# A change to a kernel

A Trainium2 kernel in raw Bass. Each change is traced through the code before it is run; then its result is given, and at the end why.

## The inputs

From the reference program:

~~~python
D_MODEL = 1024
BATCH = 1
SEQ = 256
DEPTH = 2
CTX_LEN = 256
GRID_W = 64
N_MIXERS = 2
N_HEADS = 8
HEAD_DIM = 64
V_DIM = 2 * HEAD_DIM
QK_WIDTH = N_HEADS * 2 * HEAD_DIM
V_WIDTH = N_HEADS * V_DIM
ROPE_THETA = 10000.0
ROPE_PAIRS = HEAD_DIM // 4
N_FOURIER_GROUPS = 4
FOURIER_GROUP = D_MODEL // N_FOURIER_GROUPS
D_FF = 2816
N_MOD = 9
Q_BLOCK = 128
EPS = 1e-6
N_ATTN_LAYERS = (DEPTH + N_MIXERS - 1) // N_MIXERS
N_FOURIER_LAYERS = DEPTH // N_MIXERS
DEPTH_2 = 1
CHUNK = 64
SB_BLOCK = 128
SB_HEADS = 8
SB_HEAD_DIM = 64
SB_WIDTH = SB_HEADS * SB_HEAD_DIM
RET_HEADS = 8
RET_QK_DIM = 64
RET_V_DIM = 128
RET_QK_WIDTH = RET_HEADS * RET_QK_DIM
RET_V_WIDTH = RET_HEADS * RET_V_DIM
IN_COLS = 3 * SB_WIDTH + 2 * RET_QK_WIDTH + 2 * RET_V_WIDTH
N_BRANCHES = 2
ROPE_BASE = 10000.0
N_GROUPS = 4
EXPERTS_PER_GROUP = 4
N_EXPERTS = N_GROUPS * EXPERTS_PER_GROUP
TOP_K_IN_GROUP = 2
D_FF_EXPERT = 512
_drawn_inputs = setup_inputs
def setup_inputs(seed=0):
    out = dict(first_inputs(seed))
    for name, value in second_inputs(seed + 1).items():
        if name != "x":
            out[name + "_2"] = value
    return out
def setup_inputs(seed=0):
    import zlib
    import numpy as np
    out = dict(_drawn_inputs(seed))
    spreads = {}
    factors = {'attn_q_g': 3.68,
     'attn_k_g': 4.026,
     'attn_lam_q1': 3.816,
     'attn_lam_k1': 5.071,
     'attn_lam_q2': 3.929,
     'attn_lam_k2': 8.0,
     'norm_mix_g_2': 2.679,
     'b_gate_2': 6.304,
     'ret_norm_g_2': 5.062,
     'norm_ffn_g_2': 3.184,
     'b_group_router_2': 4.149,
     'b_expert_router_2': 4.061,
     'norm_final_g_2': 2.841}
    for name, (base, spread) in spreads.items():
        noise = np.random.default_rng([zlib.crc32(name.encode()), seed]).standard_normal(out[name].shape)
        drawn = base * np.exp(spread * noise) if base else spread * noise
        out[name] = __import__('jax').numpy.asarray(drawn.astype(out[name].dtype))
    for name, factor in factors.items():
        out[name] = (out[name] * factor).astype(out[name].dtype)
    return out
~~~

## The kernel

This version passes the check below. Parts that the changes do not touch are left out, as marked.

~~~python
from contextlib import ExitStack
import numpy as np
import concourse.bass as bass
from concourse import mybir
F32 = mybir.dt.float32
F32R = mybir.dt.float32r
ALU = mybir.AluOpType
ACT = mybir.ActivationFunctionType
AX_X = mybir.AxisListType.X
P = 128
D = 1024
KD = D // P
SEQ = 256
CTX = 256
BOTH = SEQ + CTX
# ... lines 16 to 19 left out
U = 4
# ... lines 21 to 26 left out
MOD_FIRST = 3 * D // MOD_W
# ... lines 28 to 30 left out
MOD_SCALED = 6
MOD_AHEAD = 5
UNIT_ORDER = (0, 4, 1, 5, 2, 6, 3, 7, 8, 9, 10, 11)
BATCH_FIRST = (0, 2, 4, 6, 8)
# ... lines 35 to 99 left out
LINE = 64
TURN, PHASE = 256, 0
# ... lines 102 to 107 stand in the diff
_at = 0
for _name, _n in (("ident", P), ("ones", P), ("row_sums", 2 * ROW_BATCH), ("quad_sums", ROW_TILES * ROW_BATCH), ("one_row", 44), ("first", 4), ("blk64", P), ("rot16", P), ("rot32", P), ("after", P),
# ... lines 110 to 127 left out
        at, n = CONST[name]
# ... lines 129 to 144 left out
    before = (i[:, None] < i[None, :]).astype(np.float32)
# ... lines 146 to 227 left out
def build(nc, t, out):
# ... lines 229 to 233 left out
    with ExitStack() as ctx:
# ... lines 235 to 243 left out
        def sem(name):
            return ctx.enter_context(nc.semaphore(name))
        SLOT = KD * P
        raw = sb("raw", U * SLOT)
        hi_at = place[0]
        hi = sb("hi", U * SLOT, F32R)
        lo = sb("lo", U * SLOT, F32R)
        xs_at = place[0]
        xs = sb("xs", KD * BOTH)
# ... lines 253 to 276 left out
        sqsum = sb("sqsum", BOTH)
# ... lines 278 to 303 left out
        x_rstd = [sb(f"x_rstd{i}", 4 * BOTH, at=at) for i, at in enumerate((region, region + 4 * KD * BOTH))]
# ... lines 305 to 337 left out
        A.at = modw_at
# ... lines 339 to 384 left out
        raw_more = sb("raw_more", U * SLOT, at=nhi_at)
        ps = ctx.enter_context(nc.psum_tensor("ps", [P, 8 * 512], F32))
        def bank(b, n=512, first=0, parts=slice(0, P)):
            return ps[parts, 512 * b + first:512 * b + first + n]
        modps = bank(7).rearrange("p (b c) -> p b c", c=2)
        landed = [sem(f"landed{u}") for u in range(U)]
        hi_ready = sem("hi_ready")
        lo_ready = sem("lo_ready")
# ... lines 393 to 416 left out
        nlo_ready = sem("nlo_ready")
        in_x = slot_landed[MOD_NEED:MOD_FIRST]
# ... lines 419 to 425 stand in the diff
        dve_link = sem("dve_link")
        act_link = sem("act_link")
        out_done = sem("out_done")
        x_products = sem("x_products")
        x_made = sem("x_made")
# ... lines 431 to 442 left out
        def tn(name, n=0):
            if name not in TINY:
                TINY[name] = (sum(w for _, w in TINY.values()), n)
# ... lines 446 to 453 left out
        def ring(hi_, i):
            j = i % RING
            if j < U:
                return (hi if hi_ else lo)[:, j * SLOT:(j + 1) * SLOT]
            at = (j - U + (0 if hi_ else 2)) * SLOT
            return nlo[:, at:at + SLOT]
        def raw_slab(i):
            j = i % RAWS
            return (raw if j < U else raw_more)[:, j % U * SLOT:(j % U + 1) * SLOT]
# ... lines 463 to 534 left out
        def chunk(x, c, width=None, part=slice(0, BOTH)):
            width = width or (NORM_W if x is nhi or x is nlo else BOTH)
            w = (part.stop if part.stop is not None else width) - (part.start or 0)
            return x[:, bass.ds(c * width + (part.start or 0), w)]
# ... lines 539 to 604 left out
        S = {}
        def stage_sem(name):
# ... lines 607 to 613 stand in the diff
                     "xf_ready", "y_done", "y_copied", "f_done", "f_hi", "f_lo",
                     "rot_ps", "rot_done", "z_done", "sp_done", "lk_done", "suf_done",
# ... lines 616 to 641 left out
        block = ctx.enter_context(nc.Block())
        @block.sync
        def _(sp):
            def mod_unit(l, m, dst, landed_):
                sp.dma_start(dst.rearrange("p (k n) -> p k n", k=KD), k128(t["w_mod"][l])[:, :, bass.ds(m * MOD_W, MOD_W)]).then_inc(landed_, 16)
            def slab(r, u, nk, src, first=False):
                if not first:
                    sp.wait_ge(lo_ready, U * (r - 1) + u + 1)
                sp.dma_start(raw[:, u * SLOT:u * SLOT + nk * P].rearrange("p (k n) -> p k n", k=nk), src).then_inc(landed[u], 16)
            def cols_of(w, c):
                return k128(w)[:, :, bass.ds(c * P, P)]
            def first_slab(u):
                slab(0, u, KD, cols_of(t["ffn1_w_gu"][0], u // 2 + (D_FF // P if u % 2 else 0)), first=True)
            def first_unit(m):
                mod_unit(0, UNIT_ORDER[m], mod_early[m][:, :], slot_landed[m])
# ... lines 657 to 674 stand in the diff
                    first_unit(9)
                if idx == U + 3:
                    sp.wait_ge(mod_rows, 4)
                    first_unit(10)
                    sp.wait_ge(x_products, 8)
                    sp.wait_ge(x_squared, 4)
                    first_unit(11)
# ... lines 682 to 708 left out
            def late_units(js):
                for j in js:
# ... lines 711 to 714 left out
                    l, m, dst, landed_, _ = row_unit(MOD_FIRST + j)
                    mod_unit(l, m, dst[:, :], landed_)
            def ffn(name, w_gu, w_d, mods=False, ahead=None):
                at = 0
                for th, size in enumerate(THIRDS):
                    if ahead:
                        ahead(th)
                    r0, rounds, _ = ph[f"{name}.up{th}"]
# ... lines 723 to 738 left out
                    r0, rounds, _ = ph[f"{name}.down{th}"]
# ... lines 740 to 749 left out
            def plain(name, w, c0, nk=KD, after=None):
                r0, rounds, _ = ph[name]
# ... lines 752 to 768 left out
            for i, name in enumerate(("attn_lam_q1", "attn_lam_k1", "attn_lam_q2", "attn_lam_k2")):
                sp.dma_start(lamv[:, 64 * i:64 * i + 64], t[name][0:1, :].to_broadcast([P, 64])).then_inc(S["in_lam"], 16)
            sp.dma_start(half_rows[:, :], t["half_rows"]).then_inc(S["in_lam"], 16)
            plain("v", w, 2 * KD)
            plain("wo", t["attn_w_o"][0], 0)
            def waves(th):
                if th == 1:
                    sp.wait_ge(evacuated, 4 * ph["l0f2.up0"][0])
                    sp.dma_start(dft[:, :], t["dft"]).then_inc(S["in_dft"], 16)
# ... lines 778 to 781 left out
            for dst, src in ((hhi, edge_hi), (hlo, edge_lo)):
                sp.dma_start(edge_rows(dst).bitcast(F32), src[:, :].bitcast(F32)).then_inc(S["in_dft"], 16)
# ... lines 784 to 800 left out
            sp.dma_start(wr[:, :].rearrange("p (k n) -> p k n", k=KD)[:, :, 0:4], k128(t["w_group_router_2"][0])).then_inc(S["in_router"], 16)
            sp.dma_start(wr[:, :].rearrange("p (k n) -> p k n", k=KD)[:, :, 4:20], k128(t["w_expert_router_2"][0])).then_inc(S["in_router"], 16)
            sp.dma_start(rbias[:, 0:4], t["b_group_router_2"][0:1, :].to_broadcast([P, 4])).then_inc(S["in_router"], 16)
            sp.dma_start(rbias[:, 4:20], t["b_expert_router_2"][0:1, :].to_broadcast([P, 16])).then_inc(S["in_router"], 16)
# ... lines 805 to 810 left out
            sp.dma_start(slot_rows[:, :], t["slot_rows"]).then_inc(S["in_router"], 16)
            sp.dma_start(gfin[:, :], t["norm_final_g_2"].rearrange("(a n) -> a n", a=1).to_broadcast([P, D])).then_inc(S["in_router"], 16)
            sp.wait_ge(slab_done, U * (ph["wout"][0] + 2))
            groups = {}
            def group_at(p, ready):
                sp.wait_ge(S["rt_order"], ready)
# ... lines 817 to 853 left out
        def _(act):
# ... lines 855 to 859 left out
            def split_hi(r, u, nk, wait_done=True):
                act.wait_ge(landed[u], 16 * r + 16)
                if wait_done:
                    act.wait_ge(slab_done, U * (r - 1) + u + 1)
                nc.scalar.activation(hi[:, u * SLOT:u * SLOT + nk * P], raw[:, u * SLOT:u * SLOT + nk * P], ACT.Copy).then_inc(hi_ready, 1)
# ... lines 865 to 900 left out
            def row_copy(batch):
# ... lines 902 to 907 left out
                nc.scalar.activation(row_buffer(batch), bank(BATCH_BANK[batch], MOD_W), ACT.Copy).then_inc(mod_rows_copied, 1)
            def hidden_pair(r, p, T, j, split0, split1):
# ... lines 910 to 913 left out
                nc.scalar.activation(chunk(hhi, j, part=tok(T)), hf[:, p * BOTH:p * BOTH + T], ACT.Copy).then_inc(hhi_ready, 1)
                split1()
            def late_hi(late, k):
                s, gain, set_ = late
                if s == FOURIER_NORM:
                    nc.scalar.activation(xf[:, k * SEQ:(k + 1) * SEQ], chunk(xs, k, part=X_COLS), ACT.Copy, scale=gain(k)).then_inc(S["xf_ready"], 1)
# ... lines 920 to 922 left out
                nc.scalar.activation(chunk(nhi, k, part=X_COLS), chunk(xs, k, part=X_COLS), ACT.Copy, scale=gain(k)).then_inc(nhi_ready, 1)
            def hidden_pair_late(r, p, h, j, split0, split1):
# ... lines 925 to 928 left out
                nc.scalar.activation(chunk(hhi, j, part=H_COLS), hf[:, p * BOTH:p * BOTH + SEQ], ACT.Copy).then_inc(hhi_ready, 1)
                split1()
            h_at = [0]
            def ffn(name, T, squares=None, mods=False, late=None):
                for th, size in enumerate(THIRDS):
                    key = f"{name}.up{th}"
                    r0, rounds, nk = ph[key]
                    def up(i, last):
                        n_k = next_nk(key) if last else nk
                        for p in range(2):
# ... lines 939 to 945 left out
                            if mods and last and p and th == len(THIRDS) - 1:
# ... lines 947 to 949 left out
                                hidden_pair(i + r0, p, T, 2 * i + p, lambda: split_hi(i + (r0 + 1), 2, n_k), scale_and_split)
# ... lines 951 to 965 left out
            def square(s, T, k, after):
# ... lines 967 to 972 left out
                nc.scalar.activation(sq[:, (k % 2) * BOTH:(k % 2) * BOTH + T], chunk(xs, k, part=tok(T)), ACT.Square).then_inc(sq_ready, 1)
# ... lines 974 to 1000 left out
            act.wait_ge(cols_ready, 1)
# ... lines 1002 to 1010 stand in the diff
                    ins = nc.scalar.activation(chunk(wide_hi, k, part=slice(at, at + SEQ)), src[:, at:at + SEQ], ACT.Identity,
                                               bias=modc[:, 72 * c + k:72 * c + k + 1], scale=acol[:, 24 * c + k:24 * c + k + 1])
# ... lines 1013 to 1025 stand in the diff
                first_hi(k)
            row_copy(3)
            for k in (6, 7):
                first_hi(k)
# ... lines 1030 to 1036 left out
            def k_square(h):
                act.wait_ge(evacuated, U * ph["k"][0] + h + 1)
                if h >= TILES:
                    act.wait_ge(S["qk_summed"], 1)
                g = h % TILES
                nc.scalar.activation(k_sq[:, g * BOTH:(g + 1) * BOTH], qk[:, h * QKW + SEQ:(h + 1) * QKW], ACT.Square).then_inc(S["qk_sq"], 1)
            def q_square(h):
                act.wait_ge(evacuated, U * ph["q"][0] + h + 1)
                act.wait_ge(S["qk_summed"], K_BATCHES + max(h + 1 - TILES, 0))
# ... lines 1046 to 1062 left out
            def keep_v(c, half):
                if half == 0:
                    act.wait_ge(S["v_done"], c + 1)
# ... lines 1066 to 1068 left out
                nc.scalar.activation(dst, bank(half).rearrange("p (t n) -> p t n", t=2), ACT.Copy).then_inc(evacuated, 1)
            def split_after(c, u):
                split_hi(ph["v"][0] + c // 2 + 1, 2 * (c % 2) + u, KD)
# ... lines 1072 to 1081 left out
            def turned_copy(n):
# ... lines 1083 to 1087 left out
                nc.scalar.activation(dst, bank(weight_bank(n)).rearrange("p (k n) -> p k n", k=4), ACT.Copy).then_inc(S["at_copied"], 1)
# ... lines 1089 to 1095 left out
            def o_hi(h):
                act.wait_ge(S["on_turned"], h + 1)
                nc.scalar.activation(chunk(nhi, h, part=slice(0, SEQ)), bank(TURN_BANK[h % TILES], SEQ), ACT.Copy, scale=gqk[:, 0:1]).then_inc(S["on_hi"], 1)
# ... lines 1099 to 1138 left out
            for g in range(FOURIER_GROUPS):
                act.wait_ge(S["y_done"], 2 * g + 1)
                nc.scalar.activation(spectrum(g, 0), bank(SPEC_BANK[g][0], SPEC_W), ACT.Copy, scale=rstd[:, 0:1]).then_inc(S["y_copied"], 1)
            def freq_hi(g, n):
                act.wait_ge(S["f_done"], n)
                nc.scalar.activation(frequencies(hhi, g), bank(FREQ_BANK[g], SEQ + 1), ACT.Copy).then_inc(S["f_hi"], 1)
                act.wait_ge(S["f_hi"], 2 * g + 1)
                nc.scalar.activation(chunk(hhi, FOURIER_GROUPS + g, part=H_COLS)[0:P - 1], turned_tokens(hhi, g), ACT.Copy).then_inc(S["f_hi"], 1)
# ... lines 1147 to 1149 left out
            nc.scalar.activation(edge_hi[:, :], bank(EDGE_BANK, SEQ, 0, slice(0, FOURIER_GROUPS)), ACT.Copy).then_inc(S["y_copied"], 1)
# ... lines 1151 to 1156 left out
            def rows_hi(k):
                act.wait_ge(nt_ready, scaled_before(6) + k + 1)
                nc.scalar.activation(chunk(nhi, k, part=slice(0, SEQ)), nt[:, (k % 2) * BOTH:(k % 2) * BOTH + SEQ], ACT.Copy).then_inc(nhi_ready, 1)
# ... lines 1160 to 1162 left out
            def beside(T):
                for c in range(4):
                    if T == SBO_AT[c]:
                        act.wait_ge(S["sbo_done"], c + 1)
                        nc.scalar.activation(chunk(nhi, c, part=X_COLS), bank(6, SEQ), ACT.Copy).then_inc(S["sb_hi"], 1)
# ... lines 1168 to 1200 left out
            def ret_hi(h):
                act.wait_ge(S["mix_full"], h + 1)
                nc.scalar.activation(chunk(nhi, h, part=X_COLS), yr[:, h * SEQ:(h + 1) * SEQ], ACT.Copy).then_inc(S["ro_hi"], 1)
# ... lines 1204 to 1207 left out
            def mix_hi(c):
                act.wait_ge(S["gate_raw"], c + 1)
                nc.scalar.activation(chunk(nhi, c, part=slice(0, SEQ)), gates[:, c * SEQ:(c + 1) * SEQ], ACT.Copy).then_inc(S["mix_hi"], 1)
# ... lines 1211 to 1213 left out
            for q in range(4):
# ... lines 1215 to 1218 left out
                nc.scalar.activation(token_pair(uhi, q), turned_pair(q), ACT.Copy).then_inc(S["xt_hi"], 1)
# ... lines 1220 to 1225 left out
            def gather_hi(k, first):
# ... lines 1227 to 1230 left out
                nc.scalar.activation(xghi[:, at:at + SEQ], bank(4 + k % 4, SEQ), ACT.Copy, scale=col("norm_ffn", k)).then_inc(S["g_hi"], 1)
# ... lines 1232 to 1301 left out
        def _(dve):
# ... lines 1303 to 1308 left out
            def split_lo(r, u, nk):
                dve.wait_ge(hi_ready, U * r + u + 1)
                s = slice(u * SLOT, u * SLOT + nk * P)
                v.tensor_tensor(lo[:, s], raw[:, s], hi[:, s].bitcast(F32), ALU.subtract).then_inc(lo_ready, 1)
# ... lines 1313 to 1346 left out
            def late_lo(late, k):
# ... lines 1348 to 1351 left out
                v.scalar_tensor_tensor(out=chunk(nlo, k, part=X_COLS), in0=chunk(xs, k, part=X_COLS), scalar=gain(k),
                                       in1=chunk(nhi, k, part=X_COLS).bitcast(F32), op0=ALU.mult, op1=ALU.subtract).then_inc(nlo_ready, 1)
# ... lines 1354 to 1357 left out
            def late_split(name):
                r0, rounds, _ = ph[name]
# ... lines 1360 to 1372 left out
            def mod_job(r, u):
# ... lines 1374 to 1398 left out
                rest = KD - MOD_SCALED
# ... lines 1400 to 1405 left out
                dve.wait_ge(mod_link, rest * job + (rest + 2 * MOD_BOTH * (KD - 1 - rest)))
                if u == 0:
                    dve.wait_ge(mod_summed, r - 1)
                v.reduce_sum(acc(u), w[:, rest * MOD_W:].rearrange("p (k n) -> p n k", n=MOD_W), AX_X).then_inc(mod_jobs, 1)
            def hidden_pair(r, p, T, h, j, split0, split1):
# ... lines 1411 to 1418 left out
                v.tensor_tensor(chunk(hlo, j, part=tok(T)), f, chunk(hhi, j, part=tok(T)).bitcast(F32), ALU.subtract).then_inc(hlo_ready, 1)
                split1()
            def hidden_pair_late(r, p, h, j, split0, split1):
# ... lines 1422 to 1436 left out
                v.tensor_tensor(chunk(hlo, j, part=H_COLS), f, chunk(hhi, j, part=H_COLS).bitcast(F32), ALU.subtract).then_inc(hlo_ready, 1)
# ... lines 1438 to 1499 left out
            def norm_apply(s, T, gain, shift, root):
                def lo_of(k):
                    dve.wait_ge(nhi_ready, splits_before(s) + k + 1)
                    for b, at in zip(shift(k), (T - SEQ, 0)):
                        part = slice(BOTH - T + at, BOTH - T + at + SEQ)
                        f = nt[:, (k % 2) * BOTH + at:(k % 2) * BOTH + at + SEQ]
                        ins = v.scalar_tensor_tensor(out=chunk(wide_lo, k, part=part), in0=f, scalar=b,
                                                     in1=chunk(wide_hi, k, part=part).bitcast(F32), op0=ALU.add, op1=ALU.subtract)
                    ins.then_inc(nlo_ready, 1)
                for k in range(KD):
                    if k >= 2:
                        dve.wait_ge(nlo_ready, splits_before(s) + k - 1)
                    for a, at in zip(gain(k), (T - SEQ, 0)):
                        ins = v.scalar_tensor_tensor(out=nt[:, (k % 2) * BOTH + at:(k % 2) * BOTH + at + SEQ],
                                                     in0=chunk(xs, k, part=slice(BOTH - T + at, BOTH - T + at + SEQ)), scalar=a,
# ... lines 1515 to 1537 left out
            def gain_cols(sets, l, s, signal=None):
                for i, (k, _) in enumerate(sets):
# ... lines 1540 to 1543 left out
                    if signal is not None and i == len(sets) - 1:
                        ins.then_inc(signal, 1)
                        dve.wait_ge(signal, 1)
                    else:
                        link(ins)
            def gate_cols(sets, s):
                for k, _ in sets:
# ... lines 1551 to 1556 left out
            for i in range(8):
                dve.wait_ge(x_products, i + 1)
# ... lines 1559 to 1565 stand in the diff
            dve.wait_ge(var_ready, 1)
            v.reciprocal(rv_[:, 0:4], rs[:, 4:8]).then_inc(var_ready, 1)
# ... lines 1568 to 1577 stand in the diff
                for c in range(2):
                    ins = v.tensor_tensor(modc[:, 72 * c:72 * c + 2 * KD].rearrange("p (a k) -> p a k", a=2)[:, :, k0:k0 + n],
                                          modps[:, 2 * k0:2 * k0 + 2 * n, c].rearrange("p (a k) -> p a k", a=2),
                                          cols[:, B_MOD:B_MOD + 2 * KD].rearrange("p (a k) -> p a k", a=2)[:, :, k0:k0 + n], ALU.add)
                ins.then_inc(mod_copied, 1)
                dve.wait_ge(mod_copied, batch + 1)
                for c in range(2):
                    ins = v.scalar_tensor_tensor(out=acol[:, 24 * c + k0:24 * c + k0 + n], in0=modc[:, 72 * c + KD + k0:72 * c + KD + k0 + n], scalar=1.0,
                                                 in1=cols[:, VEC["norm_g"] + k0:VEC["norm_g"] + k0 + n], op0=ALU.add, op1=ALU.mult)
# ... lines 1587 to 1592 stand in the diff
                    ins = v.tensor_scalar(nt[:, (k % 2) * BOTH + at:(k % 2) * BOTH + at + SEQ], src[:, at:at + SEQ], acol[:, 24 * c + k:24 * c + k + 1],
                                          modc[:, 72 * c + k:72 * c + k + 1], ALU.mult, ALU.add)
                ins.then_inc(nt_ready, 1)
            def first_lo(k):
                dve.wait_ge(nhi_ready, k + 1)
# ... lines 1598 to 1628 stand in the diff
                dve.wait_ge(mod_copied, 5)
                gate_cols(XC, 0)
# ... lines 1631 to 1637 stand in the diff
                def evac(u, c):
                    v.tensor_copy(dst_of(c), bank(u, width)).then_inc(evacuated, 1)
# ... lines 1640 to 1650 left out
            def k_inverse():
                dve.wait_ge(S["qk_summed"], K_BATCHES)
# ... lines 1653 to 1655 left out
            def q_inverse():
                x = slice(BOTH, BOTH + 4 * HEADS)
                dve.wait_ge(S["qk_summed"], K_BATCHES + HEADS)
# ... lines 1659 to 1682 left out
            dve.wait_ge(S["in_lam"], 80)
# ... lines 1684 to 1730 left out
            def o_lo(h):
                dve.wait_ge(S["on_hi"], h + 1)
                v.scalar_tensor_tensor(out=chunk(nlo, h, part=slice(0, SEQ)), in0=bank(TURN_BANK[h % TILES], SEQ), scalar=gqk[:, 0:1],
                                       in1=chunk(nhi, h, part=slice(0, SEQ)).bitcast(F32), op0=ALU.mult, op1=ALU.subtract).then_inc(S["on_lo"], 1)
# ... lines 1735 to 1787 left out
            def freq_lo(g):
                dve.wait_ge(S["f_hi"], 2 * g + 1)
                v.tensor_tensor(frequencies(hlo, g), bank(FREQ_BANK[g], SEQ + 1), frequencies(hhi, g).bitcast(F32), ALU.subtract).then_inc(S["f_lo"], 1)
# ... lines 1791 to 1795 left out
            v.tensor_tensor(edge_lo[:, :], bank(EDGE_BANK, SEQ, 0, slice(0, FOURIER_GROUPS)), edge_hi[:, :].bitcast(F32), ALU.subtract).then_inc(S["y_copied"], 1)
# ... lines 1797 to 1805 left out
            def rows_lo(k):
                dve.wait_ge(nhi_ready, splits_before(7) + k + 1)
                v.tensor_tensor(chunk(nlo, k, part=slice(0, SEQ)), nt[:, (k % 2) * BOTH:(k % 2) * BOTH + SEQ],
                                chunk(nhi, k, part=slice(0, SEQ)).bitcast(F32), ALU.subtract).then_inc(nlo_ready, 1)
            def rows_norm(k):
                if k >= 2:
                    dve.wait_ge(nlo_ready, splits_before(7) + k - 1)
# ... lines 1813 to 1833 left out
            def beside(T):
                for c in range(4):
                    if T == SBO_LO_AT[c]:
                        dve.wait_ge(S["sb_hi"], c + 1)
                        v.tensor_tensor(chunk(nlo, c, part=X_COLS), bank(6, SEQ), chunk(nhi, c, part=X_COLS).bitcast(F32), ALU.subtract).then_inc(S["sb_lo"], 1)
                for c in range(4):
# ... lines 1840 to 1845 left out
                    if T == SUM_AT[c]:
                        dve.wait_ge(S["suf_done"], c + 1)
                        v.tensor_tensor(wk3(1), wk3(2), two(6), ALU.subtract).then_inc(S["arg_done"], 1)
# ... lines 1849 to 1886 left out
            def ret_scale(h):
                y = yr[:, h * SEQ:(h + 1) * SEQ]
                dve.wait_ge(S["ro_spread"], h + 1)
                v.scalar_tensor_tensor(out=y, in0=y, scalar=col("ret_norm", h), in1=bank(4 + h % 4, SEQ), op0=ALU.mult, op1=ALU.mult).then_inc(S["ro_scaled"], 1)
            def ret_gate(h):
                y = yr[:, h * SEQ:(h + 1) * SEQ]
                dve.wait_ge(S["ro_scaled"], h + 1)
                dve.wait_ge(evacuated, U * ph["rg"][0] + h + 1)
                v.tensor_tensor(y, y, rg[:, h * SEQ:(h + 1) * SEQ], ALU.mult).then_inc(S["mix_full"], 1)
            def ret_lo(h):
                dve.wait_ge(S["ro_hi"], h + 1)
                v.tensor_tensor(chunk(nlo, h, part=X_COLS), yr[:, h * SEQ:(h + 1) * SEQ], chunk(nhi, h, part=X_COLS).bitcast(F32), ALU.subtract).then_inc(S["ro_lo"], 1)
# ... lines 1899 to 1918 left out
            def mix_lo(c):
                dve.wait_ge(S["mix_hi"], c + 1)
                v.tensor_tensor(chunk(nlo, c, part=slice(0, SEQ)), gates[:, c * SEQ:(c + 1) * SEQ], chunk(nhi, c, part=slice(0, SEQ)).bitcast(F32),
                                ALU.subtract).then_inc(S["mix_lo"], 1)
# ... lines 1923 to 1928 left out
            dve.wait_ge(S["in_router"], 64)
            w3 = wr[:, :].rearrange("p (k n) -> p k n", k=KD)
            g3 = cols[:, VEC["norm_ffn"]:VEC["norm_ffn"] + KD].unsqueeze(2).to_broadcast([P, KD, 20])
            v.tensor_tensor(w3, w3, g3, ALU.mult).then_inc(S["router_scaled"], 1)
            plain("retout", gated(KD), first=mix)
            mix_lo(KD - 1)
            def pair_lo(q):
                dve.wait_ge(S["xt_hi"], q + 1)
                v.tensor_copy(token_pair(x_tok, q), turned_pair(q))
                v.tensor_tensor(token_pair(ulo, q), turned_pair(q), token_pair(uhi, q).bitcast(F32), ALU.subtract).then_inc(S["xt_lo"], 1)
# ... lines 1939 to 1966 left out
            dve.wait_ge(S["in_router"], 96)
# ... lines 1968 to 1995 left out
            def gather_lo(k, first):
# ... lines 1997 to 1999 left out
                v.scalar_tensor_tensor(out=xglo[:, at], in0=bank(4 + k % 4, SEQ), scalar=col("norm_ffn", k), in1=xghi[:, at].bitcast(F32),
                                       op0=ALU.mult, op1=ALU.subtract).then_inc(S["g_lo"], 1)
            def moe_split_lo(i):
# ... lines 2003 to 2006 left out
                v.tensor_tensor(ring(False, q), raw_slab(i), ring(True, q).bitcast(F32), ALU.subtract).then_inc(moe_lo, 1)
# ... lines 2008 to 2019 left out
            v.tensor_tensor(tn("d", 2), tn("v2", 2), tn("v1", 2), ALU.subtract).then_inc(S["rt_e2"], 1)
# ... lines 2021 to 2047 left out
            def hidden_lo(t_, blocks):
                for b in blocks:
# ... lines 2050 to 2052 left out
                    v.tensor_tensor(mh_of(1, t_, b), turned_of(b), mh_of(0, t_, b).bitcast(F32), ALU.subtract).then_inc(S["mh_lo_done"], 1)
            def y_lo(b):
                for n in range(2):
                    at = side(b) * D + n * 512
                    dve.wait_ge(S["yo_hi"], y_sent(b, n))
                    v.tensor_tensor(ulo[:, at:at + 512], bank(Y_BANK[b] + n), uhi[:, at:at + 512].bitcast(F32), ALU.subtract).then_inc(S["yo_lo"], 1)
# ... lines 2059 to 2104 left out
            inverse(tn("ss", 8)[:, 0:4].rearrange("p (q h) -> p h q", h=2), 12)
            dve.wait_ge(rstd_ready, 9)
# ... lines 2107 to 2112 stand in the diff
                return hi[:, u * SLOT + k * P:u * SLOT + (k + 1) * P]
            def w_lo(u, k):
                return lo[:, u * SLOT + k * P:u * SLOT + (k + 1) * P]
            def ready(r, u, first=False):
                pe.wait_ge(lo_ready, U * r + u + 1)
                if not first:
                    pe.wait_ge(evacuated, U * (r - 1) + u + 1)
            def slab(r, u, nk, T, xh, xl, part, first=False):
                ready(r, u, first)
# ... lines 2122 to 2127 left out
            def first_pair(r, nk, T, xh, xl, part, chunk_ready, first=False):
                for u in range(2):
                    ready(r, u, first)
# ... lines 2131 to 2139 left out
            def rows_pairs(name, T, side=None):
                r0, rounds, _ = ph[name]
                def two_slabs(x, p, k):
                    return x[:, 2 * p * SLOT:2 * (p + 1) * SLOT].rearrange("p (u n) -> p u n", u=2)[:, :, k * P:(k + 1) * P]
                for i in range(rounds):
                    for p in range(2):
                        ready(r0 + i, 2 * p + 1)
                        for b in range(T // P):
                            part = slice(b * P, (b + 1) * P)
                            o = bank(2 * p + b // 2, 2 * P, 2 * P * (b % 2)).rearrange("p (u n) -> p u n", u=2)
                            for k in range(KD):
                                h_, l_ = chunk(nhi, k, part=part), chunk(nlo, k, part=part)
                                pe.matmul(o, h_, two_slabs(hi, p, k), start=(k == 0), stop=False)
                                pe.matmul(o, h_, two_slabs(lo, p, k), start=False, stop=False)
                                ins = pe.matmul(o, l_, two_slabs(hi, p, k), start=False, stop=(k == KD - 1))
# ... lines 2155 to 2185 left out
            def unit_rows(m):
                batch = row_batch(m)
                first_m, n = batch_units(batch)
                q = m - first_m
                _, _, w, landed_, at = row_unit(m)
                pe.wait_ge(landed_, at)
                if q == 0 and bank_freed(batch):
                    pe.wait_ge(mod_rows_copied, bank_freed(batch))
                for k in range(KD):
                    j = k % ROW_TILES
                    first = 32 * k + 2 * (ROW_BATCH - 1 - q)
                    ins = pe.matmul(bank(BATCH_BANK[batch], MOD_W, 0, slice(32 * j, 32 * j + 32)), csil_rows[:, first:first + 32],
                                    w[:, k * MOD_W:(k + 1) * MOD_W], start=(q == 0 and k < ROW_TILES), stop=(q == n - 1 and k >= ROW_TILES))
                if q == n - 1:
                    ins.then_inc(mod_rows, 1)
# ... lines 2201 to 2211 left out
            def turn(batch):
# ... lines 2213 to 2217 left out
                for b in range(2):
                    if not rows:
                        l, m, _, _, _ = row_unit(batch_units(batch)[0])
# ... lines 2221 to 2277 left out
            def norm_sum(s, T):
                pe.wait_ge(sq_used, (KD - 1) * s)
                pe.matmul(bank(4, T), const("ones"), sqsum[:, 0:T], start=True, stop=False)
# ... lines 2281 to 2283 left out
            def normed(s):
                return lambda k: pe.wait_ge(nlo_ready, splits_before(s) + k + 1)
            def late(s):
                def chunk_ready(k):
                    if k == 4:
                        norm_sum(s, SEQ)
                    pe.wait_ge(nlo_ready, splits_before(s) + k + 1)
                return chunk_ready
            pe.wait_ge(in_const, 16)
            for i in range(8):
# ... lines 2294 to 2296 left out
                if i >= 4:
                    pe.wait_ge(x_made, i - 3)
# ... lines 2299 to 2301 left out
                ins.then_inc(x_products, 1)
            pe.wait_ge(in_vec, 16 * N_VEC_DMAS)
# ... lines 2304 to 2310 stand in the diff
            ins.then_inc(x_products, 1)
            pe.wait_ge(csil_ready, 1)
            def chunks(u, ks):
                for k in ks:
                    h_, l_ = chunk(wide_hi, k, part=tok(BOTH)), chunk(wide_lo, k, part=tok(BOTH))
                    pe.matmul(bank(u), w_hi(u, k), h_, start=(k == 0), stop=False)
                    pe.matmul(bank(u), w_hi(u, k), l_, start=False, stop=False)
                    ins = pe.matmul(bank(u), w_lo(u, k), h_, start=False, stop=(k == KD - 1))
                if k == KD - 1:
                    ins.then_inc(slab_done, 1)
            def normalised(k):
                pe.wait_ge(nlo_ready, k + 1)
            def idle_products(n):
                for _ in range(n):
                    pe.matmul(bank(3), const("ident"), chunk(xs, 0), start=True, stop=True)
            unit_rows(0)
# ... lines 2327 to 2364 stand in the diff
            row_steps(0)
            for u in range(1, U):
                chunks(u, (6, 7))
# ... lines 2368 to 2373 left out
            unit_rows(MOD_FIRST)
            unit_rows(MOD_FIRST + 1)
            pe.wait_ge(sq_used, KD - 1)
            token_sums_of(sqsum, True, False)
            pe.wait_ge(sq_ready, KD)
            token_sums_of(sq[:, (KD - 1) % 2 * BOTH:((KD - 1) % 2 + 1) * BOTH], False, True).then_inc(sq_summed, 1)
            unit_rows(MOD_FIRST + 2)
            unit_rows(MOD_FIRST + 3)
            pe.wait_ge(rstd_ready, 2)
            pe.matmul(bank(4), const("ones"), rstd[:, :], start=True, stop=True).then_inc(x_products, 1)
            turn(LATE_ROWS)
            unit_rows(MOD_FIRST + ROW_BATCH)
            def k_sums(b):
# ... lines 2387 to 2390 left out
                ins.then_inc(S["qk_summed"], 1)
            def q_sums(h):
# ... lines 2393 to 2396 left out
                ins.then_inc(S["qk_summed"], 1)
# ... lines 2398 to 2409 left out
            def k_chunk(k):
                if 0 < k < ROW_BATCH:
                    unit_rows(MOD_FIRST + ROW_BATCH + k)
                pe.wait_ge(nlo_ready, splits_before(1) + k + 1)
# ... lines 2414 to 2425 left out
            def k_spread(b):
                if b == 0:
                    pe.wait_ge(S["in_lam"], 80)
# ... lines 2429 to 2437 left out
            def value_half(i):
                c, b, part = i // 8, i % 8 // 2, i % 2
                p = c % 2
                if part == 0 and b == 0:
                    pe.wait_ge(lo_ready, U * v0 + 2 * c + 2)
# ... lines 2443 to 2453 left out
                if part and b == 1:
                    ins.then_inc(S["v_done"], 1)
# ... lines 2456 to 2920 left out
~~~

## The check

Each version is built for the chip and then run in the instruction-level simulator with its race detector on. The run must end, and the outputs must be finite and agree with the reference within bounds. A version can fail by a data race, a semaphore race, a deadlock, NaN or inf, wrong values, a read of memory that it has not written, or a refusal by the build. The simulator fills memory that was never written with NaN and refuses most reads of bytes that still belong to an earlier tile. The race detector takes semaphore waits and drains, with what follows from them, as order. Queue order serves between TensorE's matmuls and transposes, except in the row-tile case below; on another engine it does not order a compute instruction's write after an earlier compute instruction's read, whatever the distance. It also counts as data races, when nothing orders them, two engines on one PSUM bank and 32-partition quadrant, reads included; two matmuls from different row tiles of one tiling mode into one bank and quadrant; and two Pool instructions in which different Q7 cores both read or both write the same 16 partitions, the cores being counted from each operand's start partition. A wait on an engine's compute instruction covers its earlier compute instructions. Most reads of SBUF or PSUM bytes last written under another tensor's name are refused, padding included.

## Change 1, to the kernel above

~~~diff
--- before.py
+++ after.py
@@ -102,6 +102,8 @@
 NORM_W = BOTH + LINE // 4
 H_COLS = slice(CTX - LINE // 4, BOTH - LINE // 4)
 SHIFT_COLS = 2
+ROOT_BY_DVE = 3
+X_MADE_FIRST = 8 + 4 + 1
 X_SHIFT = slice(CTX, BOTH + SHIFT_COLS)
 N_COLS_LATE = SEQ + SHIFT_COLS
 CONST = {}
@@ -419,7 +421,6 @@
         x_squared = sem("x_squared")
         in_vec = sem("in_vec")
         in_const = sem("in_const")
-        vec_turned = sem("vec_turned")
         cols_ready = sem("cols_ready")
         csil_ready = sem("csil_ready")
         eps_ready = sem("eps_ready")
@@ -607,7 +608,7 @@
             if name not in S:
                 S[name] = sem(name)
             return S[name]
-        for name in ("in_lam", "v_done", "qk_summed", "in_dft", "in_dec0", "in_dec1", "ro_scaled", "in_router", "router_scaled",
+        for name in ("lo_ahead", "in_lam", "v_done", "qk_summed", "in_dft", "in_dec0", "in_dec1", "ro_scaled", "in_router", "router_scaled",
                      "qk_sq", "qk_rot", "qk_roped", "qk_ss", "qk_var", "qk_rstd", "qk_done", "s_done", "max_done", "exp_done",
                      "a_done", "at_done", "at_copied", "o_done", "o_copied", "lam",
                      "on_sq", "on_var", "on_rstd", "on_diag", "on_turned", "on_hi", "on_lo",
@@ -657,18 +658,15 @@
             for i, src in enumerate((t["ctx"], t["x"])):
                 for h in range(2):
                     sp.dma_start(xraw[:, (2 * i + h) * D:(2 * i + h + 1) * D], src[0, h * P:(h + 1) * P, :]).then_inc(in_x[2 * i + h], 16)
-            first_unit(0)
-            first_unit(1)
+            for m in (0, 1):
+                first_unit(m)
             first_slab(0)
-            first_unit(2)
-            first_unit(3)
-            first_slab(1)
-            first_slab(2)
-            first_unit(4)
-            first_unit(5)
-            first_slab(3)
-            first_unit(6)
-            first_unit(7)
+            for m in (2, 3):
+                first_unit(m)
+            for u in (1, 2, 3):
+                first_slab(u)
+            for m in (4, 5, 6, 7):
+                first_unit(m)
             def gate_units(idx):
                 if idx == U + 1:
                     first_unit(8)
@@ -1002,9 +1000,13 @@
             nc.scalar.activation(csil[:, :], cols[:, 0:16], ACT.Silu)
             nc.scalar.activation(csil_rows[:, 0:KD * 32].rearrange("p (k n) -> p k n", k=KD)[:, :, 2 * ROW_BATCH - 2:2 * ROW_BATCH], cols[:, 0:16].rearrange("p (c k) -> p k c", c=2),
                                  ACT.Silu).then_inc(csil_ready, 1)
+            act.wait_ge(x_products, 10)
+            nc.scalar.activation(sqsum[:, :], bank(4), ACT.Copy).then_inc(x_made, 1)
             def first_hi(k):
                 if k in BATCH_FIRST:
                     act.wait_ge(first_gain, BATCH_FIRST.index(k) + 1)
+                if k >= ROOT_BY_DVE:
+                    act.wait_ge(x_made, X_MADE_FIRST + k - ROOT_BY_DVE + 1)
                 src = x_rstd[k // 4][:, k % 4 * BOTH:(k % 4 + 1) * BOTH]
                 for c in range(2):
                     at = CTX * (1 - c)
@@ -1013,13 +1015,13 @@
                 ins.then_inc(nhi_ready, 1)
             row_copy(0)
             split_hi(0, 0, KD, wait_done=False)
-            for k in (0, 1):
-                first_hi(k)
+            first_hi(0)
             row_copy(1)
+            first_hi(1)
             split_hi(0, 1, KD, wait_done=False)
+            split_hi(0, 2, KD, wait_done=False)
             for k in (2, 3):
                 first_hi(k)
-            split_hi(0, 2, KD, wait_done=False)
             split_hi(0, 3, KD, wait_done=False)
             row_copy(2)
             for k in (4, 5):
@@ -1559,7 +1561,7 @@
                 half, tc = i % 2, i // 2
                 dst = xs[:, :].rearrange("p (k n) -> p k n", k=KD)[:, 4 * half:4 * half + 4, tc * P:(tc + 1) * P]
                 v.tensor_copy(dst, bank(i % 4).rearrange("p (k n) -> p k n", k=4)).then_inc(x_made, 1)
-            dve.wait_ge(vec_turned, 1)
+            dve.wait_ge(x_products, 9)
             v.tensor_copy(cols[:, :], bank(6, N_COLS)).then_inc(cols_ready, 1)
             dve.wait_ge(x_squared, 4)
             v.tensor_scalar(rs[:, 4:8], rs[:, 0:4], 1.0 / D, EPS, ALU.mult, ALU.add).then_inc(var_ready, 1)
@@ -1568,10 +1570,10 @@
             dve.wait_ge(rstd_ready, 1)
             for i in range(4):
                 v.tensor_scalar(sqsum[:, i * P:(i + 1) * P], const("ident"), rstd[:, i:i + 1], None, ALU.mult).then_inc(x_made, 1)
-            dve.wait_ge(x_products, 9)
+            dve.wait_ge(x_made, X_MADE_FIRST)
             def tokens_root(ks):
                 for k in ks:
-                    v.tensor_tensor(x_rstd[k // 4][:, k % 4 * BOTH:(k % 4 + 1) * BOTH], chunk(xs, k), bank(4), ALU.mult)
+                    v.tensor_tensor(x_rstd[k // 4][:, k % 4 * BOTH:(k % 4 + 1) * BOTH], chunk(xs, k), sqsum[:, :], ALU.mult)
             def first_take(batch):
                 k0, n = batch_units(batch)
                 dve.wait_ge(mod_first_done, batch + 1)
@@ -1587,6 +1589,10 @@
                 ins.then_inc(first_gain, 1)
                 dve.wait_ge(first_gain, batch + 1)
             def first_scale(k):
+                if k >= 2:
+                    dve.wait_ge(nlo_ready, k - 1)
+                if k >= ROOT_BY_DVE:
+                    dve.wait_ge(x_made, X_MADE_FIRST + k - ROOT_BY_DVE + 1)
                 src = x_rstd[k // 4][:, k % 4 * BOTH:(k % 4 + 1) * BOTH]
                 for c in range(2):
                     at = CTX * (1 - c)
@@ -1598,31 +1604,36 @@
                 dve.wait_ge(nt_ready, k + 1)
                 v.tensor_tensor(chunk(wide_lo, k, part=slice(0, BOTH)), nt[:, (k % 2) * BOTH:(k % 2 + 1) * BOTH],
                                 chunk(wide_hi, k, part=slice(0, BOTH)).bitcast(F32), ALU.subtract).then_inc(nlo_ready, 1)
-            def first_chunks(batch):
-                k = BATCH_FIRST[batch]
-                if k:
-                    dve.wait_ge(nlo_ready, k)
+            def first_slab_lo(u, part, signal=None):
+                dve.wait_ge(hi_ready, u + 1)
+                at = slice(u * SLOT + part.start, u * SLOT + part.stop)
+                ins = v.tensor_tensor(lo[:, at], raw[:, at], hi[:, at].bitcast(F32), ALU.subtract)
+                if signal:
+                    ins.then_inc(signal, 1)
+            ahead, rest, whole = slice(0, 2 * P), slice(2 * P, SLOT), slice(0, SLOT)
+            tokens_root(range(ROOT_BY_DVE))
+            dve.wait_ge(cols_ready, 1)
+            first_take(0)
+            first_slab_lo(0, ahead)
+            for k in (0, 1):
                 first_scale(k)
                 first_lo(k)
-                first_scale(k + 1)
-                first_lo(k + 1)
-            tokens_root(range(3))
-            dve.wait_ge(cols_ready, 1)
-            first_take(0)
-            ahead, rest = slice(0, 2 * P), slice(2 * P, KD * P)
-            dve.wait_ge(hi_ready, 1)
-            v.tensor_tensor(lo[:, ahead], raw[:, ahead], hi[:, ahead].bitcast(F32), ALU.subtract)
-            first_chunks(0)
-            v.tensor_tensor(lo[:, rest], raw[:, rest], hi[:, rest].bitcast(F32), ALU.subtract).then_inc(lo_ready, 1)
-            tokens_root(range(3, KD))
+            first_slab_lo(1, ahead, S["lo_ahead"])
             first_take(1)
-            first_chunks(1)
-            split_lo(0, 1, KD)
-            split_lo(0, 2, KD)
-            split_lo(0, 3, KD)
+            first_slab_lo(2, ahead, S["lo_ahead"])
+            first_scale(2)
+            first_slab_lo(0, rest, lo_ready)
+            first_lo(2)
+            first_slab_lo(1, rest, lo_ready)
+            first_scale(3)
+            first_lo(3)
+            first_slab_lo(2, rest, lo_ready)
+            first_slab_lo(3, whole, lo_ready)
             for batch in (2, 3):
                 first_take(batch)
-                first_chunks(batch)
+                for k in range(BATCH_FIRST[batch], BATCH_FIRST[batch] + 2):
+                    first_scale(k)
+                    first_lo(k)
             def first_gates():
                 dve.wait_ge(mod_first_done, 5)
                 take_mod(XC, 0, 16, 24)
@@ -1631,7 +1642,7 @@
                 link(v.memset(rstd[:, :], 0.0))
             ffn("l0f1", BOTH, gates_of((0, 1), 0), 1, mods=True)
             norm_var(1, P)
-            dve.wait_ge(x_products, 10)
+            dve.wait_ge(x_products, 11)
             norm_apply(1, BOTH, mod_gain((0, 1), 1), mod_shift((0, 1), 1), bank(4))
             late_split("l0f1.down2")
             def keep(dst_of, width):
@@ -2107,6 +2118,11 @@
             for h in range(2):
                 v.scalar_tensor_tensor(out=out_t[:, h * D:(h + 1) * D], in0=x_tok[:, h * D:(h + 1) * D], scalar=tn("rstd", 2)[:, h:h + 1],
                                        in1=gfin[:, :], op0=ALU.mult, op1=ALU.mult).then_inc(S["fin_out"], 1)
+        @block.gpsimd
+        def _(pool):
+            pool.wait_ge(x_made, X_MADE_FIRST)
+            for k in range(ROOT_BY_DVE, KD):
+                nc.gpsimd.tensor_tensor(x_rstd[k // 4][:, k % 4 * BOTH:(k % 4 + 1) * BOTH], chunk(xs, k), sqsum[:, :], ALU.mult).then_inc(x_made, 1)
         @block.tensor
         def _(pe):
             def w_hi(u, k):
@@ -2304,7 +2320,7 @@
             pe.transpose(bank(6, N_VEC), vrow[0:N_VEC, 0:P], const("ident")[0:N_VEC, 0:N_VEC])
             for l in range(2):
                 ins = pe.transpose(bank(6, 72, N_VEC + 72 * l), vrow[0:72, (1 + l) * P:(2 + l) * P], const("ident")[0:72, 0:72])
-            ins.then_inc(vec_turned, 1)
+            ins.then_inc(x_products, 1)
             for i in range(4):
                 pe.wait_ge(x_made, 8 + i + 1)
                 ins = pe.matmul(bank(4, P, i * P), const("ones"), sqsum[:, i * P:(i + 1) * P], start=True, stop=True)
@@ -2327,38 +2343,42 @@
             unit_rows(1)
             idle_products(1)
             turn(0)
-            idle_products(4)
-            for k in (0, 1):
-                normalised(k)
-                chunks(0, (k,))
             unit_rows(2)
             unit_rows(3)
             idle_products(1)
             turn(1)
-            idle_products(2)
-            ready(0, 0, True)
-            for k in (2, 3):
+            for k in (0, 1):
                 normalised(k)
                 chunks(0, (k,))
-            ready(0, 1, True)
-            chunks(1, range(4))
+            for u in (1, 2):
+                pe.wait_ge(S["lo_ahead"], u)
+                chunks(u, (0, 1))
+            normalised(2)
+            for u in range(2):
+                ready(0, u, True)
+                chunks(u, (2,))
+            unit_rows(4)
+            normalised(3)
+            for u in range(2):
+                chunks(u, (3,))
             ready(0, 2, True)
-            chunks(2, (0, 1))
-            unit_rows(4)
+            chunks(2, (2, 3))
             unit_rows(5)
-            chunks(2, (2, 3))
+            ready(0, 3, True)
+            chunks(3, (0,))
             turn(2)
-            ready(0, 3, True)
-            chunks(3, range(4))
+            chunks(3, (1, 2, 3))
+            normalised(4)
+            chunks(0, (4,))
             unit_rows(6)
+            chunks(1, (4,))
             unit_rows(7)
-            for k in (4, 5):
-                normalised(k)
-                chunks(0, (k,))
+            chunks(2, (4,))
             turn(3)
-            chunks(1, (4, 5))
-            chunks(2, (4, 5))
-            chunks(3, (4, 5))
+            chunks(3, (4,))
+            normalised(5)
+            for u in range(U):
+                chunks(u, (5,))
             for k in (6, 7):
                 normalised(k)
                 chunks(0, (k,))
~~~

### Trace

1. Hunks in order.
 - Constants `ROOT_BY_DVE = 3` and `X_MADE_FIRST = 13`.
 - Semaphore `vec_turned` removed; stage semaphore `lo_ahead` added.
 - SP: the first slabs and units are reordered.
 - ACT: new copy of `bank(4)` into `sqsum`, incrementing `x_made`; `first_hi` waits on `x_made` for k≥3; splits and row copies reordered.
 - DVE: the `cols` copy waits `x_products` 9; `tokens_root` reads `sqsum`; `first_scale` gains waits; low halves of slabs 0, 1, 2 are cut in two; the late wait on `x_products` becomes 11.
 - Pool: new block writing `x_rstd` for k=3..7.
 - PE: the vector transposes increment `x_products`; `chunks`, `unit_rows` and `turn` are reordered.

2. Count of `x_products`. Eight groups of transposes give 8, the vector transposes give 9, the four `ones` matmuls give 10, and the later `rstd` matmul gives 11. All are PE increments in program order. DVE waits 9 before copying bank 6, ACT waits 10 before reading bank 4, and DVE waits 11 before `norm_apply`. SP's wait for 8 keeps its meaning. The counts agree.

3. Count of `x_made`. DVE gives 8 copies and 4 diagonals, so 12. PE waits 9..12 for the diagonals. Can ACT's increment meet one of those? ACT has waited `x_products` 10, which follows PE's wait for 12, so ACT's can only be the 13th. Pool waits 13, so its increments are 14..18. `first_hi(3)` and `first_scale(3)` wait 13+0+1=14; k=5 waits 16; k=7 waits 18. Each value has one possible producer.

4. ACT's `sqsum` write. PE read the diagonals from `sqsum`; were those reads over? `x_products` 10 is on the last of the four matmuls, and MATMULs complete in order by the Trainium skill's TensorE page. Bank 4 has been fully written, 4×128 columns. DVE and Pool both wait 13 before reading `sqsum`. A ScalarE read of PSUM is legal, and the name `sqsum` is the last writer's name.

5. Pool operands: `chunk(xs, k)`, `sqsum` and `x_rstd` are all SBUF fp32, 512 wide, so the GPSIMD ban on PSUM is respected, which explains routing the root through SBUF. `xs` was complete at `x_made` 8. Each Q7 core works on its own 16 partitions, counted from each operand's start partition, and every operand here starts at partition 0, so these consecutive Pool instructions share nothing across cores. Could a later writer of `sqsum`, `xs` or region bytes overtake Pool? DVE's `first_scale(7)` and ACT's `first_hi(7)` wait 18, before either goes on to the ffn. What occupied those bytes earlier is in left-out lines; Pool starts after PE's transposes, and through ACT's copy after ACT's earlier work.

6. DVE's own roots k=0..2 carry no increment. `first_hi(0)` waits `first_gain` 1, issued after them, and DVE itself waits `first_gain` in `first_take(0)`. That covers both readers.

7. The `nt` double buffer: `first_scale(2)` rewrites half 0, read by `first_lo(0)`; it waits `nlo_ready` 1. For k=5 it waits 4, given by `first_lo(3)`; for k=7 it waits 6. `first_scale(2)` now stands before `first_lo(2)` with a slab subtraction between, harmless because `first_lo` still waits `nt_ready` k+1. ACT does not read `nt` here.

8. Slab low halves. `chunks(0, (0,))` needs `lo` columns 0..127 of slab 0 without `ready`. `first_slab_lo(0, ahead)` precedes `first_lo(0)` on DVE, and `normalised(0)` waits that later increment, which covers it. The `hi` slab is ordered through DVE's `hi_ready` wait. For u=1 and 2, `lo_ahead` 1 and 2 cover columns 0..255, exactly k=0 and 1. k=2 onwards waits `ready(0,u)`: `lo_ready` rises 1, 2, 3, 4 by u, as before. SP's round-1 overwrite of `raw` waits the same counts, after both pieces.

9. Deadlock, by hand.
 - PE does units 0, 1, then `turn(0)` after ACT's `row_copy(0)`.
 - DVE takes batch 0 and splits slab 0 (`hi_ready` 1 precedes `first_hi(0)` on ACT).
 - ACT's `row_copy(1)` needs units 2 and 3, which PE now issues before any `normalised`. That matters: `first_lo(1)` needs `first_hi(1)`, behind `row_copy(1)`, and PE is not blocked.
 - `turn(1)` follows; `first_take(1)` completes; `first_hi(2)` gets `first_gain` 2; `first_hi(3)` needs Pool's 14.
 - PE's `ready(0,3)` needs `split_hi(0,3)`, after `first_hi(3)`, with no PE dependence left.
 - `row_copy(2)` needs units 4, 5, both before `turn(2)`. `normalised(4)` comes after `turn(2)`.
 - Units 6, 7 precede `turn(3)`; `row_copy(3)` sits behind `first_hi(5)`, needing `first_gain` 3 and `x_made` 16. `normalised(5)` needs only batch 2. k=6, 7 follow `turn(3)`.
 No cycle appears.

10. Bank 7: can `turn(1)` write `modps` while `first_take(0)` reads it, now that `normalised(1)` no longer stands before it? The transposed rows come from `row_copy(1)`, behind `first_hi(0)` on ACT, which waited `first_gain` 1, after DVE's read. Likewise `row_copy(2)` follows `first_hi(2)` and `row_copy(3)` follows `first_hi(4)`. The wait inside `turn` is left out, but it must exist for its operand. The order also protects the row buffers.

11. Other PSUM banks. Chunk accumulations stay in banks 0..3, each opened by `start=(k == 0)`; `idle_products` in bank 3 ends before `chunks(3, (0,))`. `unit_rows` keeps its `bank_freed` wait. `BATCH_BANK` is left out. Bank 4 could not have served batch 0 or 1 earlier, since DVE was then still reading it; it is now freed sooner. Bank 6 was copied before `csil_ready`, which PE awaits.

12. `slab_done` is still incremented in u order at k=7, so `split_hi` of round 1 is unaffected. The sum order per bank stays k=0..7, so values do not change.

13. No fault was found. The riskiest new access is `turn(1)` rewriting bank 7 ahead of `normalised(0)`, closed by `act.wait_ge(first_gain, BATCH_FIRST.index(k) + 1)` in `first_hi(0)` before `row_copy(1)`. The residual risk is in left-out bank and region placement. The forecast is a pass.

Verdict before the run: it passes the check (chance of passing: 83 in 100).

### Result

The version passed the check. It also gave the right result on a Trainium2 chip.

## Why change 1 passed

A near version failed with a data race:

~~~text
PsumBankConflict: PSUM bank conflict (core 0): Activation READ(ps) and the earlier DVE READ(ps) both use PSUM bank 4, partitions 0-31, and nothing orders them: the earlier instruction is DVE instruction #21 and engine Activation is only synchronized with DVE instructions through #18.
Prior Instruction I-5443 : DVE TensorTensor out=[dt.float32@x_rstd0_100_set+1024:[[2048, 128], [1, 512]]] in=[dt.float32@xs_52_set+1024:[[4096, 128], [1, 512]], dt.float32@ps_set+2048:[[4096, 128], [1, 512]]] op=AluOpType.mult 
[cut]
~~~

From that version to this one:

~~~diff
--- before.py
+++ after.py
@@ -1571,8 +1571,8 @@
             for i in range(4):
                 v.tensor_scalar(sqsum[:, i * P:(i + 1) * P], const("ident"), rstd[:, i:i + 1], None, ALU.mult).then_inc(x_made, 1)
-            dve.wait_ge(x_products, 10)
+            dve.wait_ge(x_made, X_MADE_FIRST)
             def tokens_root(ks):
                 for k in ks:
-                    v.tensor_tensor(x_rstd[k // 4][:, k % 4 * BOTH:(k % 4 + 1) * BOTH], chunk(xs, k), bank(4), ALU.mult)
+                    v.tensor_tensor(x_rstd[k // 4][:, k % 4 * BOTH:(k % 4 + 1) * BOTH], chunk(xs, k), sqsum[:, :], ALU.mult)
             def first_take(batch):
                 k0, n = batch_units(batch)
~~~

The easiest place to break is PSUM bank 4. After this change ACT reads it with `nc.scalar.activation(sqsum[:, :], bank(4), ACT.Copy)` as soon as `act.wait_ge(x_products, 10)` is met.

The near version let DVE wait for the same value, `dve.wait_ge(x_products, 10)`, and multiply by `bank(4)` in `tokens_root`. Both engines were then released by the same PE increment, and nothing ordered the two reads. The message names the pair: an Activation READ and a DVE READ of bank 4. The DVE one reads `xs` at +1024 and `ps` at +2048, which is k=2 of `tokens_root(range(ROOT_BY_DVE))`. ACT was synchronized with DVE only through #18, likely the last diagonal product, whose `x_made` count PE waits for.

The rule comes from the message and the check: two engines on one bank and quadrant are a conflict, reads included. The PSUM page of the Trainium skill agrees, reporting that read against read raises the error on trn2. The near version on a chip: not run.

The passing version reads `sqsum[:, :]` instead, so in this phase only ACT reads bank 4. `dve.wait_ge(x_made, X_MADE_FIRST)` needs the 13th increment, which is ACT's after 8 + 4 from DVE, so DVE's reads of `sqsum` follow the copy.

The trace in hindsight. The forecast was right. Step 4 decided it, with the count in step 3: ACT's increment is the 13th, and DVE and Pool wait for it before reading `sqsum`. It justified that wait as order on `sqsum`, and did not ask whether ACT and DVE could read bank 4 together, which is what the near version's run shows. Step 13 put the greatest risk in `turn(1)` on bank 7 instead.

Steps 5, 10 and 11 rest partly on left-out lines: the earlier use of the region, the wait inside `turn`, and `BATCH_BANK`. The simulator pass settles that the checker found no race there, and the chip run that the result was right in that run.

To carry over. When a change adds a second engine's read of a PSUM bank, check that every other engine's reads of that bank are ordered with it or moved to the SBUF copy; two waits on the same producer count do not order the two readers.
